# A change to a kernel

A Trainium2 kernel in Tile for eight cores. Each change is traced through the code before it is run; then its result is given, and at the end why.

## The inputs

From the reference program:

~~~python
D_MODEL = 2048
BATCH = 1
SEQ = 256
DEPTH = 1
N_MIXERS = 2
N_META = 16
CONV_WIDTH = 31
HEAD_DIM = 64
N_HEADS = D_MODEL // HEAD_DIM
N_KV_HEADS = N_HEADS // 8
GROUP = N_HEADS // N_KV_HEADS
WINDOW = 128
BLOCK = 128
N_BUCKETS = 32
MAX_DISTANCE = 128
D_FF = ((8 * D_MODEL + 3 * 256 - 1) // (3 * 256)) * 256
QKV_WIDTH = (N_HEADS + 2 * N_KV_HEADS) * HEAD_DIM
RMS_EPS = 1e-6
LN_EPS = 1e-5
NEG_INF = -1e30
kernel_name = 'hybrid_conformer_conv_swa_sink_block'
_drawn_inputs = setup_float32
def setup_float32(seed: int = 0) -> dict:
    key = jax.random.key(0)
    ks = list(jax.random.split(key, 24))
    n_conv = len(range(0, DEPTH, N_MIXERS))
    n_attn = len(range(1, DEPTH, N_MIXERS))
    D, F, H = D_MODEL, D_FF, N_HEADS * HEAD_DIM
    def nrm(k, shape, scale):
        return jax.random.normal(k, shape, jnp.float32) * scale
    def gain(k, shape):
        return 1.0 + nrm(k, shape, 0.02)
    return {
        'x': nrm(ks[0], (BATCH, SEQ, D), 1.0),
        'meta_tokens': nrm(ks[1], (N_META, D), 1.0),
        'rel_bias': nrm(ks[2], (N_BUCKETS, N_HEADS), 0.5),
        'conv_w_in': nrm(ks[3], (n_conv, D, 2 * D), D ** -0.5),
        'conv_b_in': nrm(ks[4], (n_conv, 2 * D), 0.02),
        'conv_w_dw': nrm(ks[5], (n_conv, CONV_WIDTH, D), CONV_WIDTH ** -0.5),
        'conv_b_dw': nrm(ks[6], (n_conv, D), 0.02),
        'conv_ln_g': gain(ks[7], (n_conv, D)),
        'conv_ln_b': nrm(ks[8], (n_conv, D), 0.02),
        'conv_w_out': nrm(ks[9], (n_conv, D, D), D ** -0.5),
        'conv_b_out': nrm(ks[10], (n_conv, D), 0.02),
        'attn_w_qkv': nrm(ks[11], (n_attn, D, QKV_WIDTH), D ** -0.5),
        'attn_b_qkv': nrm(ks[12], (n_attn, QKV_WIDTH), 0.02),
        'attn_sinks': nrm(ks[13], (n_attn, N_HEADS), 0.5),
        'attn_w_o': nrm(ks[14], (n_attn, H, D), H ** -0.5),
        'attn_b_o': nrm(ks[15], (n_attn, D), 0.02),
        'norm_mix_pre': gain(ks[16], (DEPTH, D)),
        'norm_mix_post': gain(ks[17], (DEPTH, D)),
        'norm_ffn_pre': gain(ks[18], (DEPTH, D)),
        'norm_ffn_post': gain(ks[19], (DEPTH, D)),
        'ffn_w_gate': nrm(ks[20], (DEPTH, D, F), D ** -0.5),
        'ffn_w_up': nrm(ks[21], (DEPTH, D, F), D ** -0.5),
        'ffn_w_down': nrm(ks[22], (DEPTH, F, D), F ** -0.5),
    }
def setup_float32(seed=0):
    import zlib
    import numpy as np
    out = dict(_drawn_inputs(seed))
    spreads = {}
    factors = {'conv_b_in': 3.016,
     'conv_ln_g': 2.866,
     'conv_ln_b': 3.44,
     'norm_mix_pre': 3.159,
     'norm_mix_post': 3.411,
     'norm_ffn_pre': 3.412,
     'norm_ffn_post': 17.952,
     'conv_b_dw': 4.245,
     'conv_b_out': 4.488}
    for name, (base, spread) in spreads.items():
        noise = np.random.default_rng([zlib.crc32(name.encode()), seed]).standard_normal(out[name].shape)
        drawn = base * np.exp(spread * noise) if base else spread * noise
        out[name] = jnp.asarray(drawn.astype(out[name].dtype))
    for name, factor in factors.items():
        out[name] = (out[name] * factor).astype(out[name].dtype)
    return out
def setup_inputs():
    return {k: jnp.asarray(v).astype(jnp.bfloat16) for k, v in setup_float32(0).items()}
~~~

## The kernel

This version passes the check below.

~~~python
from concourse import mybir
import concourse.bass as bass
C8 = ("core_a", "core_b", "hbm")
BF = mybir.dt.bfloat16
F32 = mybir.dt.float32
ALU = mybir.AluOpType
ACT = mybir.ActivationFunctionType
AXX = mybir.AxisListType.X
E = mybir.EngineType
D = 2048
KT = 16
OWN = 256
FF = 704
W = 31
RMS_EPS = 1e-6
LN_EPS = 1e-5
PARTS = ((0, 384), (384, FF))
def input_shard_spec():
    return {
        "conv_w_dw": (None, None, C8),
        "conv_b_dw": (None, C8),
        "conv_ln_g": (None, C8),
        "conv_ln_b": (None, C8),
        "conv_w_out": (None, None, C8),
        "conv_b_out": (None, C8),
        "norm_mix_post": (None, C8),
        "norm_ffn_pre": (None, C8),
        "ffn_w_gate": (None, None, C8),
        "ffn_w_up": (None, None, C8),
        "ffn_w_down": (None, C8, None),
    }
def kernel(tc, ins, outs):
    nc = tc.nc
    groups = [list(range(8))]
    with tc.sbuf_pool(name="cst", bufs=1) as cst, tc.sbuf_pool(name="wk", bufs=2) as wk, tc.psum_pool(
        name="pacc", bufs=6
    ) as pacc, tc.psum_pool(name="pt", bufs=2) as pt:
        def sb(name, shape, dt=BF):
            return cst.tile(shape, dt, name=name)
        stg = [sb(f"stg{h}", [128, 8, 2, 6], F32) for h in range(2)]
        actg = [[sb(f"actg{h}{m}", [128, 8, 128]) for m in range(2)] for h in range(2)]
        s1g = [sb(f"s1g{h}", [128, 8], F32) for h in range(2)]
        s2g = [sb(f"s2g{h}", [128, 8], F32) for h in range(2)]
        htg = [[sb(f"htg{h}{m}", [128, 8, 128]) for m in range(2)] for h in range(2)]
        hres = [sb(f"hres{h}", [128, OWN]) for h in range(2)]
        rsa = sb("rsa", [128, 8, OWN])
        rsg = [sb(f"rsg{n}", [128, 512]) for n in range(3)] + [sb(f"rsg{n}", [128, OWN]) for n in (3, 4)]
        fin = [sb(f"fin{h}", [128, 8, OWN]) for h in range(2)]
        xnb = [sb(f"xnb{m}", [128, 8, 128]) for m in range(2)]
        sxg = sb("sxg", [128, 8], F32)
        every = stg + s1g + s2g + hres + fin + xnb + [sxg]
        for h in range(2):
            every += actg[h] + htg[h]
        every += rsg + [rsa]
        idf = sb("idf", [128, 128], F32)
        nc.gpsimd.memset(idf[:], 0.0)
        nc.gpsimd.affine_select(
            out=idf[:], in_=idf[:], compare_op=ALU.not_equal, fill=1.0, base=0,
            pattern=[[-1, 128]], channel_multiplier=1,
        )
        with tc.manual_schedule(engines={E.PE, E.Activation, E.DVE, E.Pool, E.SP}), tc.collective(
            replica_groups=groups, shared_outs=[t[:] for t in every], sems=34
        ) as cc:
            free = iter(cc.sems)
            def send(dst, src, **how):
                s = next(free)
                inc = cc.remote_dma_broadcast_einops(dst, src, remote_sem=s, **how)
                cc.wait_inc(s, inc, acquire=[dst])
            x = ins["x"][0]
            xt = [sb(f"xt{q}", [128, 512]) for q in range(4)]
            xm = sb("xm", [128, OWN])
            cva = sb("cva", [16, 128])
            cvb = sb("cvb", [12, 128])
            wdw = sb("wdw", [W + 1, OWN])
            brow = sb("brow", [128, OWN])
            nc.sync.dma_start(out=cva[:], in_=ins["norm_mix_pre"][0].rearrange("(k p) -> k p", p=128))
            nc.scalar.dma_start(out=xt[0][:], in_=x[0:128, 0:512])
            nc.sync.dma_start(out=xt[1][:], in_=x[0:128, 512:1024])
            nc.scalar.dma_start(out=xm[:], in_=ins["meta_tokens"][:, :].rearrange("t (j c) -> (t j) c", j=8))
            nc.scalar.dma_start(out=xt[2][:], in_=x[0:128, 1024:1536])
            nc.scalar.dma_start(out=xt[3][:], in_=x[0:128, 1536:2048])
            nc.gpsimd.dma_start(out=wdw[0:W, :], in_=ins["conv_w_dw"][0])
            nc.gpsimd.dma_start(out=wdw[W : W + 1, :], in_=ins["conv_b_dw"][:, :])
            for v, i in (("conv_ln_g", 2), ("conv_ln_b", 4), ("norm_ffn_pre", 6)):
                nc.gpsimd.dma_start(out=cvb[i : i + 2, :], in_=ins[v][0].rearrange("(k p) -> k p", p=128))
            pid = nc.sync.partition_id()
            warm = sb("warm", [128, 256])
            nc.vector.memset(warm[:], 1.0)
            act_warm = sb("act_warm", [128, 2], F32)
            nc.vector.memset(act_warm[:], 0.0)
            nhalf = sb("nhalf", [128, 2], F32)
            nc.vector.memset(nhalf[:], -0.5)
            nc.scalar.activation(out=act_warm[:, 0:1], in_=act_warm[:, 1:2], func=ACT.Silu)
            wps = pt.tile([128, 256], F32, name="wps", tag="t")
            def warmup(n):
                for _ in range(n):
                    nc.tensor.matmul(wps[:], lhsT=warm[:, 0:128], rhs=warm[:], start=True, stop=True)
            warmup(9)
            up = sb("up", [128, 2, 30 + 272])
            at = [sb(f"at{h}", [128, 6, 128]) for h in range(2)]
            nc.vector.memset(up[:, :, 0:30], 0.0)
            for h in range(2):
                nc.vector.memset(at[h][64:128, 5, :], 0.0)
            nc.vector.memset(brow[:].bitcast(F32), 0.0)
            idb = sb("idb", [128, 128])
            nc.vector.tensor_copy(idb[:], idf[:])
            mk = sb("mk", [128, 64])
            nc.vector.tensor_tensor(out=mk[:], in0=idf[:, 0:64], in1=idf[:, 64:128], op=ALU.add)
            two = sb("two", [128, 128])
            nc.vector.memset(two[:], 2.0)
            wi = [sb(f"wi{c}", [128, 4, 2, OWN]) for c in range(4)]
            win = ins["conv_w_in"][0].rearrange("(kt p) (h n) -> p kt h n", p=128, h=2)
            bin_ = ins["conv_b_in"][0].rearrange("(h n) -> h n", h=2)
            for c in range(4):
                for h in range(2):
                    nc.sync.dma_start(
                        out=wi[c][:, :, h, :], in_=win[:, 4 * c : 4 * c + 4, h, bass.ds(pid * OWN, OWN)]
                    )
                if c == 1:
                    own = bass.ds(pid * OWN, OWN)
                    for i, src in ((0, bin_[1, own]), (10, bin_[0, own]), (8, ins["norm_mix_pre"][0, own])):
                        nc.sync.dma_start(out=cvb[i : i + 2, :], in_=src.rearrange("(k p) -> k p", p=128))
            xo = [sb(f"xo{h}", [128, OWN]) for h in range(2)]
            nc.sync.dma_start(out=xo[1][:], in_=x[128:256, bass.ds(pid * OWN, OWN)])
            wo = sb("wo", [128, KT, OWN])
            wos = ins["conv_w_out"][0].rearrange("(kt p) n -> p kt n", p=128)
            gmp = sb("gmp", [128, OWN])
            wg = [sb(f"wg{k}", [128, FF]) for k in range(KT)]
            wu = [sb(f"wu{k}", [128, FF]) for k in range(KT)]
            gfp = sb("gfp", [128, OWN])
            wd = sb("wd", [128, 6, D])
            wds = ins["ffn_w_down"][0]
            stream = []
            for c in range(4):
                stream.append((wo[:, 4 * c : 4 * c + 4, :], wos[:, 4 * c : 4 * c + 4, :]))
            stream.append((xo[0][:], x[0:128, bass.ds(pid * OWN, OWN)]))
            stream.append((gmp[:], ins["norm_mix_post"][0:1, :].broadcast_to([128, OWN])))
            for k in range(KT):
                m, r = k // 8, k % 8
                rows = slice(256 * r + 128 * m, 256 * r + 128 * m + 128)
                stream.append((wg[k][:], ins["ffn_w_gate"][0][rows, :]))
                stream.append((wu[k][:], ins["ffn_w_up"][0][rows, :]))
            stream.append((gfp[:], ins["norm_ffn_post"].rearrange("o (g c) -> o g c", g=8).broadcast_to([16, 8, OWN])))
            for n in range(4):
                cs_ = slice(512 * n, 512 * n + 512)
                for k in (0, 2):
                    stream.append(
                        (wd[:, k : k + 2, cs_], wds[128 * k : 128 * k + 256, cs_].rearrange("(k p) n -> p k n", p=128))
                    )
                stream.append((wd[:, 4, cs_], wds[512:640, cs_]))
                stream.append((wd[0:64, 5, cs_], wds[640:FF, cs_]))
            stream = iter(stream)
            def load(n, gate):
                for i in range(n):
                    nxt = next(stream, None)
                    if nxt is None:
                        return
                    d = nc.sync.dma_start(out=nxt[0], in_=nxt[1])
                    if i == 0 and gate is not None:
                        tc.add_manual_dep(
                            d.ins,
                            gate.ins.name,
                            mybir.DependencyInfo(mybir.DependencyClass.Sync, mybir.DependencyReason.DATA),
                            reason="weights after the exchange",
                        )
            def rpow(dst, v):
                nc.gpsimd.tensor_tensor(out=dst, in0=v, in1=nhalf[:, 0:1], op=ALU.pow)
            def mean_eps(src, scale, eps, n):
                v = wk.tile([128, 1], F32, name="v")
                j = wk.tile([128, 8], F32, name="vj")
                nc.vector.tensor_scalar(
                    out=j[:, 0:n], in0=src, scalar1=scale, scalar2=eps, op0=ALU.mult, op1=ALU.add, accum_out=v[:]
                )
                return v
            def affine1(src, scale, eps):
                v = wk.tile([128, 1], F32, name="v1")
                nc.vector.tensor_scalar(out=v[:], in0=src, scalar1=scale, scalar2=eps, op0=ALU.mult, op1=ALU.add)
                return v
            junk_a = sb("junk_a", [128, 512])
            junk_v = sb("junk_v", [128, 512])
            xn = sb("xn", [128, KT, 144])
            gpre = sb("gpre", [128, 16], F32)
            cvt = sb("cvt", [128, 12], F32)
            hbig, lng, lnb, gffn = cvt[:, 0:2], cvt[:, 2:4], cvt[:, 4:6], cvt[:, 6:8]
            gown, bia = cvt[:, 8:10], cvt[:, 10:12]
            dwt = sb("dwt", [128, 2, W + 1])
            dg = [sb(f"dg{m}", [128, W + 1, 64]) for m in range(2)]
            def dg_pool(m, i):
                p = slice(64 * i, 64 * i + 64)
                nc.gpsimd.affine_select(
                    out=dg[m][p], in_=dwt[p, m, :].unsqueeze(2).broadcast_to([64, W + 1, 64]),
                    compare_op=ALU.is_equal, fill=0.0, base=0, pattern=[[0, W + 1], [-1, 64]], channel_multiplier=1,
                )
            def dg_dve(m, lo, hi):
                nc.vector.tensor_tensor(
                    out=dg[m][:, lo:hi], in0=dwt[:, m, lo:hi].unsqueeze(2).broadcast_to([128, hi - lo, 64]),
                    in1=mk[:].unsqueeze(1).broadcast_to([128, hi - lo, 64]), op=ALU.mult,
                )
            sq = sb("sq", [128, 4], F32)
            dgx = [sb(f"dgx{h}", [128, 128]) for h in range(2)]
            def sq_act(q):
                nc.scalar.activation(out=junk_a[:], in_=xt[q][:], func=ACT.Square, accum_out=sq[:, q : q + 1])
            def sq_dve(q):
                nc.vector.scalar_tensor_tensor(
                    out=junk_v[:], in0=xt[q][:], scalar=1.0, in1=xt[q][:],
                    op0=ALU.mult, op1=ALU.mult, accum_out=sq[:, q : q + 1],
                )
            def xpose(q, pool=pt, tag="t"):
                tp = pool.tile([128, 4, 128], BF, name="tp", tag=tag)
                for j in range(4):
                    nc.tensor.transpose(tp[:, j, :], xt[q][:, 128 * j : 128 * j + 128], idb[:])
                return tp
            def evac(q, tp, eng, lo=0, hi=4):
                if eng == "v":
                    nc.vector.tensor_tensor(
                        out=xn[:, 4 * q + lo : 4 * q + hi, 16:144], in0=tp[:, lo:hi, :],
                        in1=gpre[:, 4 * q + lo : 4 * q + hi].unsqueeze(2).broadcast_to([128, hi - lo, 128]),
                        op=ALU.mult,
                    )
                else:
                    for j in range(lo, hi):
                        nc.scalar.activation(
                            out=xn[:, 4 * q + j, 16:144], in_=tp[:, j, :], func=ACT.Copy,
                            scale=gpre[:, 4 * q + j : 4 * q + j + 1],
                        )
            def dwt_t(m):
                dwt_p = pt.tile([128, W + 1], BF, name="dwt_p", tag="t")
                nc.tensor.transpose(dwt_p[:], wdw[:, 128 * m : 128 * m + 128], idb[0 : W + 1, 0 : W + 1])
                nc.vector.tensor_scalar(
                    out=dwt[:, m, :], in0=dwt_p[:], scalar1=0.5, scalar2=None, op0=ALU.mult
                )
            gp_p = pt.tile([128, 16], BF, name="gp_p", tag="t")
            nc.tensor.transpose(gp_p[:], cva[:], idb[0:16, 0:16])
            nc.vector.tensor_copy(gpre[:], gp_p[:])
            t0_ = xpose(0, pacc, "acc")
            evac(0, t0_, "v")
            t1_ = xpose(1, pacc, "acc")
            evac(1, t1_, "a")
            tpm = pt.tile([128, 2, 128], BF, name="tpm", tag="t")
            for m in range(2):
                nc.tensor.transpose(tpm[:, m, :], xm[:, 128 * m : 128 * m + 128], idb[:])
            for m in range(2):
                nc.vector.tensor_tensor(
                    out=xn[:].rearrange("p (j m) t -> p m j t", m=2)[:, m, :, 0:16],
                    in0=tpm[:, m, :].rearrange("p (t j) -> p j t", j=8),
                    in1=gpre[:].rearrange("p (j m) -> p m j", m=2)[:, m, :].unsqueeze(2).broadcast_to([128, 8, 16]),
                    op=ALU.mult,
                )
            t2_ = xpose(2)
            evac(2, t2_, "v")
            wps = pacc.tile([128, 256], F32, name="wps", tag="acc")
            warmup(3)
            dwt_t(0)
            acc = {}
            for q in range(4):
                sq_act(q)
            sm = sb("sm", [128, 1], F32)
            tsm = sb("tsm", [128, 16], F32)
            nc.vector.tensor_reduce(out=tsm[:], in_=idf[:].rearrange("p (t g) -> p t g", g=8), axis=AXX, op=ALU.add)
            same = sb("same", [128, 128], F32)
            nc.vector.tensor_copy(
                same[:].rearrange("p (t g) -> p t g", g=8), tsm[:].unsqueeze(2).broadcast_to([128, 16, 8])
            )
            def s1_alloc(h):
                n = (144, 128)[h]
                acc[h] = [
                    [pacc.tile([128, n], F32, name=f"acc{i}{m}", tag="acc") for m in range(2)] for i in range(2)
                ]
            ORD = (tuple(range(KT)), tuple(range(0, KT, 2)) + tuple(range(1, KT, 2)))
            def s1_mm(h, j, i, m):
                k = ORD[h][j]
                rhs = xn[:, k, :] if h == 0 else xnb[k % 2][:, k // 2, :]
                nc.tensor.matmul(
                    acc[h][i][m][:], lhsT=wi[k // 4][:, k % 4, i, 128 * m : 128 * m + 128],
                    rhs=rhs, start=(j == 0), stop=(j == KT - 1),
                )
            def s1_k(h, js):
                for j in js:
                    for i in range(2):
                        for m in range(2):
                            s1_mm(h, j, i, m)
            def s1_tail(h, js, m):
                for i in (1, 0):
                    for j in js:
                        s1_mm(h, j, i, m)
            NT = (144, 128)
            rb = [sb(f"rb{h}", [128, NT[h]], F32) for h in range(2)]
            gr = [[[sb(f"gr{h}{i}{m}", [128, NT[h]], F32) for m in range(2)] for i in range(2)] for h in range(2)]
            tha = [[[sb(f"tha{h}{i}{m}", [128, NT[h]], F32) for m in range(2)] for i in range(2)] for h in range(2)]
            def glu_scale(h, i, m):
                nc.vector.tensor_tensor(out=gr[h][i][m][:], in0=acc[h][i][m][:], in1=rb[h][:], op=ALU.mult)
            def glu_act(h, i, m):
                if i == 1:
                    nc.scalar.activation(
                        out=tha[h][1][m][:], in_=gr[h][1][m][:], func=ACT.Tanh, bias=hbig[:, m : m + 1], scale=0.5
                    )
                else:
                    nc.scalar.activation(
                        out=tha[h][0][m][:], in_=gr[h][0][m][:], func=ACT.Identity, bias=bia[:, m : m + 1]
                    )
            def glu_part(h, i, m):
                glu_scale(h, i, m)
                glu_act(h, i, m)
            def glu_mul(h, m):
                lo = (30, 174)[h]
                nc.vector.scalar_tensor_tensor(
                    out=up[:, m, lo : lo + NT[h]], in0=tha[h][1][m][:], scalar=1.0, in1=tha[h][0][m][:],
                    op0=ALU.add, op1=ALU.mult,
                )
            cp = {}
            st = [sb(f"st{h}", [128, 2, 6], F32) for h in range(2)]
            def conv(h, m):
                t0 = 16 + 128 * h
                cb = [pacc.tile([128, 128], F32, name=f"cb{i}", tag="acc") for i in range(2)]
                for q in range(16):
                    for i in range(2):
                        p = slice(64 * i, 64 * i + 64)
                        for j in range(2):
                            k = 2 * q + j
                            rhs = up[p, m, t0 + k : t0 + k + 128] if k < W else two[p, :]
                            nc.tensor.matmul(
                                cb[i][64 * j : 64 * j + 64, :], lhsT=dg[m][p, k, :], rhs=rhs,
                                start=(q == 0), stop=(q == 15),
                            )
                return cb
            def conv_ev(h, m, cb):
                ev = [sb(f"ev{h}{m}{i}", [128, 128]) for i in range(2)]
                nc.vector.tensor_copy(ev[0][:], cb[0][:])
                nc.scalar.copy(out=ev[1][:], in_=cb[1][:])
                return ev
            def conv_sum(h, m, ev):
                cp[h, m] = pacc.tile([128, 128], F32, name=f"cp{m}", tag="acc")
                for i in range(2):
                    nc.tensor.matmul(cp[h, m][:, 64 * i : 64 * i + 64], lhsT=ev[i][:], rhs=mk[:], start=True, stop=True)
            def stats(h, m):
                return nc.vector.bn_stats(out=st[h][:, m, :], in_=cp[h, m][:])
            def send_stats(h):
                send(stg[h][:], st[h][:], repeat="R p m j -> S p R m j")
            mvr = {}
            def ln_stats(h):
                mv = sb(f"mv{h}", [128, 2], F32)
                nc.vector.bn_aggr(out=mv[:], in_=stg[h][:])
                v = affine1(mv[:, 1:2], 1.0, LN_EPS)
                rs = sb(f"rs{h}", [128, 1], F32)
                rpow(rs[:], v[:])
                mvr[h] = (mv, rs)
            ys = {}
            def ln_y(h, m):
                mv, rs = mvr[h]
                ys[h, m] = sb(f"y{h}{m}", [128, 128])
                return nc.vector.tensor_scalar(
                    out=ys[h, m][:], in0=cp[h, m][:], scalar1=mv[:, 0:1], scalar2=rs[:],
                    op0=ALU.subtract, op1=ALU.mult,
                )
            def ln_t(h):
                for m in range(2):
                    yp = pt.tile([128, 128], BF, name="yp", tag="t")
                    nc.tensor.transpose(yp[:], ys[h, m][:], idb[:])
                    a = sb(f"a{h}{m}", [128, 128])
                    i = nc.scalar.activation(
                        out=a[:], in_=yp[:], func=ACT.Silu, bias=lnb[:, m : m + 1], scale=lng[:, m : m + 1]
                    )
                    send(actg[h][m][:], a[:], repeat="R p t -> S p R t")
                return i
            po, u2, hb = {}, {}, {}
            def wout_pe(h, m):
                if m == 0:
                    po[h] = pacc.tile([128, OWN], F32, name="po", tag="acc")
                    nc.tensor.matmul(po[h][:], lhsT=warm[:, 0:128], rhs=brow[:], start=True, stop=False)
                for r in range(8):
                    i = nc.tensor.matmul(
                        po[h][:], lhsT=actg[h][m][:, r, :], rhs=wo[:, 2 * r + m, :], start=False,
                        stop=(m == 1 and r == 7),
                    )
                return i
            def wout_post(h):
                j1 = wk.tile([128, OWN], BF, name="j1")
                s1 = sb(f"s1{h}", [128, 1], F32)
                nc.scalar.activation(out=j1[:], in_=po[h][:], func=ACT.Square, accum_out=s1[:])
                send(s1g[h][:], s1[:], repeat="R p o -> S p (R o)")
                u2[h] = sb(f"u2{h}", [128, OWN], F32)
                nc.vector.tensor_tensor(out=u2[h][:], in0=po[h][:], in1=gmp[:], op=ALU.mult)
            r1s = {}
            def h_r1(h):
                v = mean_eps(s1g[h][:], 1.0 / D, RMS_EPS, 8)
                r1s[h] = sb(f"r1{h}", [128, 1], F32)
                rpow(r1s[h][:], v[:])
                hb[h] = sb(f"hb{h}", [128, OWN])
            def h_hb(h, m):
                c = slice(128 * m, 128 * m + 128)
                return nc.vector.scalar_tensor_tensor(
                    out=hb[h][:, c], in0=u2[h][:, c], scalar=r1s[h][:], in1=xo[h][:, c], op0=ALU.mult, op1=ALU.add
                )
            def h_t(h):
                for m in range(2):
                    hp = pt.tile([128, 128], BF, name="hp", tag="t")
                    nc.tensor.transpose(hp[:], hb[h][:, 128 * m : 128 * m + 128], idb[:])
                    hg = sb(f"hg{h}{m}", [128, 128])
                    i = nc.scalar.activation(out=hg[:], in_=hp[:], func=ACT.Copy, scale=gffn[:, m : m + 1])
                    send(htg[h][m][:], hg[:], repeat="R p t -> S p R t")
                return i
            s2 = {}
            def h_rest(h):
                j2 = wk.tile([128, OWN], BF, name="j2")
                s2[h] = sb(f"s2{h}", [128, 1], F32)
                nc.scalar.activation(out=j2[:], in_=hb[h][:], func=ACT.Square, accum_out=s2[h][:])
                send(s2g[h][:], s2[h][:], repeat="R p o -> S p (R o)")
                send(hres[h][:], hb[h][:], rearrange="R (S t) c -> S (t R) c", sizes={"t": 16})
            r2s = {}
            def r2(h):
                v = mean_eps(s2g[h][:], 1.0 / D, RMS_EPS, 8)
                r2s[h] = sb(f"r2{h}", [128, 1], F32)
                rpow(r2s[h][:], v[:])
            pgu = {}
            def gu_mm(h, p, ks):
                lo, hi = PARTS[p]
                if ks[0] == 0:
                    pgu[h, p] = [pacc.tile([128, hi - lo], F32, name=f"pg{j}", tag="acc") for j in range(2)]
                for k in ks:
                    for o, w in zip(pgu[h, p], (wg, wu)):
                        nc.tensor.matmul(
                            o[:], lhsT=htg[h][k // 8][:, k % 8, :], rhs=w[k][:, lo:hi],
                            start=(k == 0), stop=(k == KT - 1),
                        )
            fas = {}
            def gu_act(h, p):
                lo, hi = PARTS[p]
                n = hi - lo
                sg = wk.tile([128, 384], F32, name="sg")
                nc.scalar.activation(out=sg[:, 0:n], in_=pgu[h, p][0][:], func=ACT.Silu, scale=r2s[h][:])
                fas[h, p] = sb(f"fa{h}{p}", [128, n])
                nc.vector.scalar_tensor_tensor(
                    out=fas[h, p][:], in0=pgu[h, p][1][:], scalar=r2s[h][:], in1=sg[:, 0:n],
                    op0=ALU.mult, op1=ALU.mult,
                )
            def gu_t(h, p):
                lo, hi = PARTS[p]
                n = hi - lo
                tp2 = pt.tile([128, 3, 128], BF, name="tp2", tag="t")
                for j in range(3):
                    w_ = min(128, n - 128 * j)
                    nc.tensor.transpose(tp2[0:w_, j, :], fas[h, p][:, 128 * j : 128 * j + w_], idb[:])
                k0, full = lo // 128, n // 128
                nc.vector.tensor_copy(at[h][:, k0 : k0 + full, :], tp2[:, 0:full, :])
                if n % 128:
                    nc.scalar.copy(out=at[h][0 : n % 128, k0 + full, :], in_=tp2[0 : n % 128, full, :])
            dba = sb("dba", [128, D])
            def down_a(n):
                pd = [pacc.tile([128, 256], F32, name=f"pd{i}", tag="acc") for i in range(2)]
                for k in range(6):
                    for i in range(2):
                        nc.tensor.matmul(
                            pd[i][:], lhsT=at[0][:, k, :], rhs=wd[:, k, 512 * n + 256 * i : 512 * n + 256 * i + 256],
                            start=(k == 0), stop=(k == 5),
                        )
                nc.scalar.copy(out=dba[:, 512 * n : 512 * n + 256], in_=pd[0][:])
                nc.vector.tensor_copy(dba[:, 512 * n + 256 : 512 * n + 512], pd[1][:])
            def send_a():
                send(rsa[:], dba[:], rearrange="R (S t) (g c) -> S (t g) R c", sizes={"t": 16, "g": 8})
            def sum_a():
                pf[0] = sb("pfa", [128, OWN], F32)
                nc.vector.tensor_reduce(
                    out=pf[0][:], in_=rsa[:].rearrange("p r c -> p c r"), axis=AXX, op=ALU.add
                )
            def down_b(n):
                pd = [pacc.tile([128, 256], F32, name=f"pd{i}", tag="acc") for i in range(2)]
                for k in range(6):
                    for i in range(2):
                        nc.tensor.matmul(
                            pd[i][:], lhsT=at[1][:, k, :], rhs=wd[:, k, 512 * n + 256 * i : 512 * n + 256 * i + 256],
                            start=(k == 0), stop=(k == 5),
                        )
                db = sb(f"db{n}", [128, 512])
                nc.scalar.copy(out=db[:, 0:256], in_=pd[0][:])
                nc.vector.tensor_copy(db[:, 256:512], pd[1][:])
                send(rsg[n][:], db[:], rearrange="R (S t) c -> S (R t) c", sizes={"t": 16})
            def down_last(i):
                pd = [pacc.tile([128, 128], F32, name=f"pe{j}", tag="acc") for j in range(2)]
                for k in range(6):
                    for j in range(2):
                        c = 1536 + 256 * i + 128 * j
                        nc.tensor.matmul(
                            pd[j][:], lhsT=at[1][:, k, :], rhs=wd[:, k, c : c + 128], start=(k == 0), stop=(k == 5),
                        )
                db = sb(f"dbl{i}", [128, 256])
                nc.scalar.copy(out=db[:, 0:128], in_=pd[0][:])
                nc.vector.tensor_copy(db[:, 128:256], pd[1][:])
                send(rsg[3 + i][:], db[:], rearrange="R (S t) c -> S (R t) c", sizes={"t": 16})
            pf = {}
            def fin_mm(gs):
                if gs[0] == 0:
                    pf[1] = pt.tile([128, OWN], F32, name="pf", tag="t")
                for g in gs:
                    rhs = rsg[g // 2][:, 256 * (g % 2) : 256 * (g % 2) + 256] if g < 6 else rsg[g - 3][:]
                    nc.tensor.matmul(
                        pf[1][:], lhsT=sel[:, g].rearrange("p t g -> p (t g)"), rhs=rhs,
                        start=(g == 0), stop=(g == 7),
                    )
            s3s, fgs = {}, {}
            def fin_sq(h):
                j3 = wk.tile([128, OWN], BF, name="j3")
                s3s[h] = sb(f"s3{h}", [128, 1], F32)
                nc.scalar.activation(out=j3[:], in_=pf[h][:], func=ACT.Square, accum_out=s3s[h][:])
                fgs[h] = sb(f"fg{h}", [128, OWN], F32)
                nc.vector.tensor_tensor(out=fgs[h][:], in0=pf[h][:], in1=gfp[:], op=ALU.mult)
            def fin_end(h):
                ps = pt.tile([128, 1], F32, name="ps", tag="t")
                nc.tensor.matmul(ps[:], lhsT=same[:], rhs=s3s[h][:], start=True, stop=True)
                v = affine1(ps[:], 1.0 / D, RMS_EPS)
                r3 = sb(f"r3{h}", [128, 1], F32)
                rpow(r3[:], v[:])
                fo = sb(f"fo{h}", [128, OWN])
                nc.vector.scalar_tensor_tensor(
                    out=fo[:], in0=fgs[h][:], scalar=r3[:], in1=hres[h][:], op0=ALU.mult, op1=ALU.add
                )
                na = (1, 4)[h]
                for a in range(na):
                    ps_ = slice(128 // na * a, 128 // na * (a + 1))
                    send(fin[h][ps_], fo[ps_], repeat="R p c -> S p R c")
                    if h == 1:
                        fin_store(h, a)
            def fin_store(h, a):
                na = (1, 4)[h]
                eng = (nc.sync, nc.scalar)[a % 2]
                return eng.dma_start(
                    out=outs[0][0, 128 * h : 128 * h + 128, :].rearrange(
                        "(r a t) (g c) -> a (t g) r c", a=na, t=16 // na, g=8
                    )[a],
                    in_=fin[h][128 // na * a : 128 // na * (a + 1)],
                )
            load(3, None)
            s1_alloc(0)
            def sm_meta():
                nc.vector.scalar_tensor_tensor(
                    out=junk_v[:, 0:OWN], in0=xm[:], scalar=1.0, in1=xm[:], op0=ALU.mult, op1=ALU.mult,
                    accum_out=sm[:],
                )
            def s1_c(c, i, ms=(0, 1)):
                for j in range(4 * c, 4 * c + 4):
                    for m in ms:
                        s1_mm(0, j, i, m)
            s1_c(0, 0)
            t3_ = xpose(3)
            evac(3, t3_, "v")
            dwt_t(1)
            dg_pool(0, 0)
            sm_meta()
            s1_c(0, 1)
            nc.scalar.dma_start(out=brow[0:1, :], in_=ins["conv_b_out"][:, :])
            s1_c(1, 0)
            pm = pt.tile([128, 1], F32, name="pm", tag="t")
            nc.tensor.matmul(pm[:], lhsT=same[:], rhs=sm[:], start=True, stop=True)
            v2 = sb("v2", [128, 2], F32)
            r2x = sb("r2x", [128, 2], F32)
            nc.vector.tensor_scalar(
                out=v2[:, 1:2], in0=pm[:], scalar1=1.0 / D, scalar2=RMS_EPS, op0=ALU.mult, op1=ALU.add
            )
            j4 = sb("j4", [128, 4], F32)
            nc.vector.tensor_scalar(
                out=j4[:], in0=sq[:], scalar1=1.0 / D, scalar2=RMS_EPS, op0=ALU.mult, op1=ALU.add,
                accum_out=v2[:, 0:1],
            )
            nc.gpsimd.tensor_tensor(out=r2x[:], in0=v2[:], in1=nhalf[:], op=ALU.pow)
            dg_pool(0, 1)
            dg_dve(1, 0, 16)
            s1_c(1, 1)
            cv_p = pt.tile([128, 12], BF, name="cv_p", tag="t")
            nc.tensor.transpose(cv_p[:], cvb[:], idb[0:12, 0:12])
            nc.vector.tensor_scalar(out=cvt[:, 0:2], in0=cv_p[:, 0:2], scalar1=0.5, scalar2=None, op0=ALU.mult)
            nc.vector.tensor_copy(cvt[:, 2:12], cv_p[:, 2:12])
            zm = sb("zm", [128, 16])
            nc.vector.tensor_scalar(
                out=zm[:], in0=tsm[:], scalar1=r2x[:, 1:2], scalar2=0.125, op0=ALU.mult, op1=ALU.mult
            )
            nc.vector.tensor_scalar(out=dgx[0][:], in0=idb[:], scalar1=r2x[:, 0:1], scalar2=None, op0=ALU.mult)
            dg_dve(1, 16, 32)
            s1_c(2, 0)
            rb_p = pt.tile([128, 144], F32, name="rb_p", tag="t")
            nc.tensor.matmul(rb_p[:, 0:16], lhsT=warm[:, 0:128], rhs=zm[:], start=True, stop=True)
            nc.tensor.matmul(rb_p[:, 16:144], lhsT=warm[:, 0:128], rhs=dgx[0][:], start=True, stop=True)
            nc.scalar.copy(out=rb[0][:], in_=rb_p[:])
            s1_c(2, 1)
            s1_c(3, 0)
            glu_part(0, 0, 0)
            glu_scale(0, 0, 1)
            s1_c(3, 1, (0,))
            glu_part(0, 1, 0)
            glu_act(0, 0, 1)
            s1_c(3, 1, (1,))
            glu_scale(0, 1, 1)
            glu_mul(0, 0)
            glu_act(0, 1, 1)
            glu_mul(0, 1)
            xp = pt.tile([128, 2, 128], BF, name="xp", tag="t")
            for m in range(2):
                nc.tensor.transpose(xp[:, m, :], xo[1][:, 128 * m : 128 * m + 128], idb[:])
            for m in range(2):
                xg = sb(f"xg{m}", [128, 128])
                g = nc.scalar.activation(out=xg[:], in_=xp[:, m, :], func=ACT.Copy, scale=gown[:, m : m + 1])
                send(xnb[m][:], xg[:], repeat="R p t -> S p R t")
            load(3, g)
            sx = sb("sx", [128, 1], F32)
            nc.scalar.activation(out=junk_a[:, 0:OWN], in_=xo[1][:], func=ACT.Square, accum_out=sx[:])
            send(sxg[:], sx[:], repeat="R p o -> S p (R o)")
            cb0 = conv(0, 0)
            cb1 = conv(0, 1)
            ev0 = conv_ev(0, 0, cb0)
            ev1 = conv_ev(0, 1, cb1)
            conv_sum(0, 0, ev0)
            stats(0, 0)
            vx = mean_eps(sxg[:], 1.0 / D, RMS_EPS, 8)
            rx = sb("rx", [128, 1], F32)
            rpow(rx[:], vx[:])
            conv_sum(0, 1, ev1)
            g = stats(0, 1)
            send_stats(0)
            load(3, g)
            s1_alloc(1)
            s1_k(1, range(0, 4))
            nc.vector.tensor_scalar(out=dgx[1][:], in0=idb[:], scalar1=rx[:], scalar2=None, op0=ALU.mult)
            nc.gpsimd.memset(wd[64:128, 5, :].bitcast(F32), 0.0)
            rb_p = pt.tile([128, 128], F32, name="rb_p", tag="t")
            nc.tensor.matmul(rb_p[:], lhsT=warm[:, 0:128], rhs=dgx[1][:], start=True, stop=True)
            nc.scalar.copy(out=rb[1][:], in_=rb_p[:])
            ln_stats(0)
            ln_y(0, 0)
            ln_y(0, 1)
            s1_k(1, range(4, 11))
            g = ln_t(0)
            load(5, g)
            tsel = sb("tsel", [128, 16], F32)
            nc.vector.tensor_reduce(
                out=tsel[:], in_=idf[:].rearrange("p (r t) -> p t r", t=16), axis=AXX, op=ALU.add
            )
            sel = sb("sel", [128, 8, 16, 8])
            nc.gpsimd.memset(sel[:], 0.0)
            for g in range(8):
                nc.gpsimd.tensor_copy(sel[:, g, :, g], tsel[:])
            s1_tail(1, range(11, 16), 0)
            glu_part(1, 1, 0)
            glu_part(1, 0, 0)
            s1_tail(1, range(11, 16), 1)
            glu_part(1, 1, 1)
            glu_mul(1, 0)
            glu_part(1, 0, 1)
            glu_mul(1, 1)
            wout_pe(0, 0)
            g = wout_pe(0, 1)
            wout_post(0)
            load(4, g)
            cb0 = conv(1, 0)
            cb1 = conv(1, 1)
            ev0 = conv_ev(1, 0, cb0)
            ev1 = conv_ev(1, 1, cb1)
            conv_sum(1, 0, ev0)
            stats(1, 0)
            conv_sum(1, 1, ev1)
            g2 = stats(1, 1)
            send_stats(1)
            load(2, g2)
            h_r1(0)
            h_hb(0, 0)
            h_hb(0, 1)
            g = h_t(0)
            load(5, g)
            h_rest(0)
            def gu0(ks):
                for k in ks:
                    for p in range(2):
                        gu_mm(0, p, [k])
            gu0(range(0, 5))
            ln_stats(1)
            ln_y(1, 0)
            ln_y(1, 1)
            g = ln_t(1)
            load(5, g)
            gu0(range(5, 9))
            wout_pe(1, 0)
            g = wout_pe(1, 1)
            wout_post(1)
            load(3, g)
            h_r1(1)
            gu0(range(9, 13))
            h_hb(1, 0)
            h_hb(1, 1)
            g = h_t(1)
            load(100, g)
            h_rest(1)
            r2(0)
            gu0(range(13, 16))
            r2(1)
            gu_act(0, 0)
            gu_act(0, 1)
            gu_mm(1, 0, range(0, 5))
            gu_t(0, 0)
            gu_mm(1, 0, range(5, 9))
            gu_t(0, 1)
            gu_mm(1, 0, range(9, 16))
            gu_act(1, 0)
            gu_mm(1, 1, range(0, 6))
            gu_t(1, 0)
            gu_mm(1, 1, range(6, 16))
            gu_act(1, 1)
            down_a(0)
            gu_t(1, 1)
            down_a(1)
            down_a(2)
            down_a(3)
            send_a()
            down_b(0)
            down_b(1)
            sum_a()
            fin_sq(0)
            down_b(2)
            down_last(0)
            fin_end(0)
            down_last(1)
            fin_store(0, 0)
            fin_mm(range(0, 8))
            fin_sq(1)
            fin_end(1)
~~~

## The check

Each version is built for the chip and then run in the instruction-level simulator with its race detector on. The run must end, and the outputs must be finite and agree with the reference within bounds. A version can fail by a data race, a semaphore race, a deadlock, NaN or inf, wrong values, a read of memory that it has not written, or a refusal by the build. The simulator fills memory that was never written with NaN and refuses most reads of bytes that still belong to an earlier tile. Tile gives a tile its slot at its first write; tiles of one tag take their slots in the order in which the code first writes them, while other ready work may be reordered; a deadlock over slots is found when the kernel is built.

## Change 1, to the kernel above

~~~diff
--- before.py
+++ after.py
@@ -575,21 +575,22 @@
             nc.vector.tensor_scalar(out=dgx[0][:], in0=idb[:], scalar1=r2x[:, 0:1], scalar2=None, op0=ALU.mult)
             dg_dve(1, 16, 32)
             s1_c(2, 0)
+            s1_c(2, 1)
             rb_p = pt.tile([128, 144], F32, name="rb_p", tag="t")
             nc.tensor.matmul(rb_p[:, 0:16], lhsT=warm[:, 0:128], rhs=zm[:], start=True, stop=True)
             nc.tensor.matmul(rb_p[:, 16:144], lhsT=warm[:, 0:128], rhs=dgx[0][:], start=True, stop=True)
             nc.scalar.copy(out=rb[0][:], in_=rb_p[:])
-            s1_c(2, 1)
-            s1_c(3, 0)
-            glu_part(0, 0, 0)
-            glu_scale(0, 0, 1)
-            s1_c(3, 1, (0,))
+            s1_c(3, 1)
             glu_part(0, 1, 0)
-            glu_act(0, 0, 1)
-            s1_c(3, 1, (1,))
-            glu_scale(0, 1, 1)
+            glu_part(0, 1, 1)
+            s1_c(3, 0, (0,))
+            glu_scale(0, 0, 0)
+            nc.gpsimd.tensor_scalar(
+                out=tha[0][0][0][:], in0=gr[0][0][0][:], scalar1=bia[:, 0:1], scalar2=None, op0=ALU.add
+            )
+            s1_c(3, 0, (1,))
+            glu_part(0, 0, 1)
             glu_mul(0, 0)
-            glu_act(0, 1, 1)
             glu_mul(0, 1)
             xp = pt.tile([128, 2, 128], BF, name="xp", tag="t")
             for m in range(2):
@@ -618,7 +619,6 @@
             s1_alloc(1)
             s1_k(1, range(0, 4))
             nc.vector.tensor_scalar(out=dgx[1][:], in0=idb[:], scalar1=rx[:], scalar2=None, op0=ALU.mult)
-            nc.gpsimd.memset(wd[64:128, 5, :].bitcast(F32), 0.0)
             rb_p = pt.tile([128, 128], F32, name="rb_p", tag="t")
             nc.tensor.matmul(rb_p[:], lhsT=warm[:, 0:128], rhs=dgx[1][:], start=True, stop=True)
             nc.scalar.copy(out=rb[1][:], in_=rb_p[:])
@@ -628,6 +628,7 @@
             s1_k(1, range(4, 11))
             g = ln_t(0)
             load(5, g)
+            nc.gpsimd.memset(wd[64:128, 5, :].bitcast(F32), 0.0)
             tsel = sb("tsel", [128, 16], F32)
             nc.vector.tensor_reduce(
                 out=tsel[:], in_=idf[:].rearrange("p (r t) -> p t r", t=16), axis=AXX, op=ALU.add
@@ -649,21 +650,20 @@
             wout_post(0)
             load(4, g)
             cb0 = conv(1, 0)
+            ev0 = conv_ev(1, 0, cb0)
+            h_r1(0)
             cb1 = conv(1, 1)
-            ev0 = conv_ev(1, 0, cb0)
+            h_hb(0, 0)
+            h_hb(0, 1)
+            g = h_t(0)
             ev1 = conv_ev(1, 1, cb1)
             conv_sum(1, 0, ev0)
             stats(1, 0)
             conv_sum(1, 1, ev1)
             g2 = stats(1, 1)
+            h_rest(0)
             send_stats(1)
-            load(2, g2)
-            h_r1(0)
-            h_hb(0, 0)
-            h_hb(0, 1)
-            g = h_t(0)
-            load(5, g)
-            h_rest(0)
+            load(7, g)
             def gu0(ks):
                 for k in ks:
                     for p in range(2):
~~~

### Trace

1. The diff, in order.
 (a) `s1_c(2, 1)` moves above the `rb_p` matmuls: PE order, `acc[0][1][*]`, tag "t".
 (b) Chunk 3 runs i=1 first (both m), then i=0 m=0, then i=0 m=1. The `glu_part`/`glu_scale` calls follow that order: `gr`, `tha`, `rb`, `acc[0]`.
 (c) `glu_act(0, 0, 0)`, an ACT Identity with bias, becomes `nc.gpsimd.tensor_scalar` into `tha[0][0][0]`.
 (d) The `wd[64:128, 5, :]` memset moves on Pool from before the second `rb_p` to after `ln_t(0)` and `load(5, g)`.
 (e) `conv_ev(1, 0, cb0)` and `h_r1(0)` move between the two convs. `h_hb(0, *)` and `h_t(0)` move before `conv_ev(1, 1, cb1)`. `h_rest(0)` moves before `send_stats(1)`. Touched: tags "acc", "t", "v", "vj", "j2" and the order of sends.
 (f) `load(2, g2)` and `load(5, g)` become `load(7, g)`.

2. (a) and (b): does every accumulation group still run j=0..15 once, with start first and stop last? `s1_mm` uses `start=(j == 0), stop=(j == KT - 1)`. For i=1: `s1_c(0,1)` j 0-3, `s1_c(1,1)` 4-7, `s1_c(2,1)` 8-11, `s1_c(3,1)` 12-15, each for m=0 and 1. For i=0, chunks 0 to 2 run with both m; then `s1_c(3, 0, (0,))` gives 12-15 for m=0 and `s1_c(3, 0, (1,))` gives 12-15 for m=1. Each of four groups has 16 matmuls. The four tiles are 144 fp32 = 576 bytes, one bank each, so interleaving cannot clear another group's bits; the Trainium skill's PSUM page limits the clear to the written bank. Complete.

3. Are all `glu_scale` reads placed after their stop? (0,1,0) and (0,1,1) follow `s1_c(3, 1)`. (0,0,0) follows `s1_c(3, 0, (0,))`. `glu_part(0, 0, 1)` follows `s1_c(3, 0, (1,))`. `rb[0]` is written by `nc.scalar.copy(out=rb[0][:], in_=rb_p[:])` before all of them. The tag "t" order stays cv_p, rb_p, xp: `s1_c` allocates nothing there.

4. Could in-order queues wait in a ring here? PE: chunk 2, rb_p, chunk 3 i=1, chunk 3 i=0. `rb_p` needs `zm` and `dgx[0]` (DVE), which need `r2x` (Pool pow), which needs `v2` (DVE) from `pm` and `sq`. All precede in their queues. The `rb_p` slot needs an earlier "t" tile free: `pm`'s reader is the `v2` op, `cv_p`'s are the two `cvt` ops, all earlier on DVE. ACT: rb copy, Tanh m=0, Tanh m=1, Identity (0,0,1). DVE: scales (1,0), (1,1), (0,0), (0,1), then both `glu_mul`. Every edge points to earlier work. No ring.

5. (c): is the new Pool operation legal and equal in value? Operands: `gr[0][0][0]` [128,144] F32 in SBUF, `bia[:, 0:1]` from `cvt` F32 in SBUF, output `tha[0][0][0]` F32 in SBUF. No PSUM operand, so the ban on GpSimd in PSUM is not met. `bia` is `cvt[:, 10:12]`, written by `nc.vector.tensor_copy(cvt[:, 2:12], cv_p[:, 2:12])`. The replaced op computed Identity(in + bias), scale 1; the new one adds the same bias with `ALU.add` and `scalar2=None`. `glu_act` used `bia[:, m : m + 1]` with m=0: same column. The scalar is [128,1], one per partition, and has the tensor's dtype.

6. Who orders it? Writer of `gr[0][0][0]` is DVE `glu_scale(0, 0, 0)`, printed just before; reader of `tha[0][0][0]` is `glu_mul(0, 0)`, after. `tha[0][0][0]` is no longer written by ACT anywhere else for h=0: the calls left are `glu_part(0,1,0)`, `(0,1,1)`, `(0,0,1)`. So all four `tha[0]` tiles have exactly one writer. Tile draws both cross-engine edges. Pool compute neighbours are `dg_pool(0, 1)` before and `rpow(rx)` after. The first is lane-local, and `rpow(rx)` writes other bytes. The skill's warning about different Q7 cores does not apply, since each partition reads only itself.

7. (d): could `wd[64:128, 5, :]` be read unwritten, or clash with a load? Its readers are `down_a`/`down_b`/`down_last` with `wd[:, k, ...]` at k=5, much later. The stream writes `wd[0:64, 5, cs_]` only, plus k=0..4, so the bytes are disjoint from the memset. Stream index: 4 wo, xo, gmp, 32 wg/wu, gfp = 39 entries before the first wd load. Loads issued by the new place: 3+3+3+5 = 14. Thus even the wd loads come later in the code. The bitcast is 2048 bf16 = 1024 F32, an even width. Closed.

8. (e), PSUM slots of "acc": first writes on PE in order are acc[1] x4, po0, cb0 x2, cb1 x2, cp10, cp11, then pgu. The moved lines allocate only hp in "t", so this order is unchanged. At cb1: po0 at most 1, cb0 2, cb1 2 = 5 of 6, with acc[1] consumed by the glu calls before `wout_pe(0, 0)`. At cp10 the sixth slot serves; at cp11, cb0 has been freed by `conv_ev(1, 0, cb0)`, and po0 by `wout_post(0)`. In "t", hp twice follows the two yp of `ln_t(0)`, whose readers are ACT Silu earlier.

9. Can the earlier `h_r1(0)` on DVE block something that it needs? It waits for `s1g[0]`, sent in `wout_post(0)` from ACT Square of `po[0]`. That needs `wout_pe(0, *)`, all before conv(1,0) on PE. ACT's Square stands before `conv_ev(1, 0)`'s copy. Every core sends `s1` before any later point, so no cross-core ring. `conv(1, 1)` on PE needs `up`, `dg[1]` and slots, none of which sits behind `h_r1(0)` on DVE: `glu_mul(1, 1)` is earlier.

10. Then `h_hb(0, *)` needs `r1s[0]` (Pool pow), `u2[0]` (DVE, in `wout_post`), `xo[0]`. `xo[0]` is stream index 4, within the first 3+3 loads; `gmp` is index 5. PE transposes hp after conv(1,1); ACT scales into hg, then copies `ev[1]` of cb1; DVE copies `ev[0]` after `h_hb`. PE `conv_sum(1, 0)` waits for ev0, already issued. The chain DVE h_hb → PE hp → ACT hg → ACT ev1 → PE conv_sum(1,1) is forward only.

11. Sends: does the new order break semaphore matching? Each send takes `s = next(free)` and waits with `cc.wait_inc(s, inc, acquire=[dst])`. The number of sends is unchanged. `htg[0][0]`, `htg[0][1]`, `s2g[0]`, `hres[0]` now come before `stg[1]`, identically in the one program all eight cores run. No semaphore is shared. `send_stats(1)` still follows both `stats(1, m)`, and `ln_stats(1)` still follows it. `h_rest(0)` reads `hb[0]`, complete after both `h_hb`. Its sources, `s2` and `hb`, are not rewritten later.

12. Scratch tags: "v"/"vj" are used in order vx, h_r1(0), h_r1(1), r2(0), r2(1), unchanged; `ln_stats(1)` uses "v1". j2 is used first in `h_rest(0)`, as before.

13. (f): which `g` gates? `g = h_t(0)` returns the last hg activation; `conv_ev`, `conv_sum` and `stats` do not rebind it. `g2` is now only unused. Total loads by `gu0(range(0, 5))`: 3+3+3+5+4+7 = 25, minus the 6 leading entries = 19, so wg/wu for k=0..8 plus wg[9] precede the reads of k=0..4. Next 5 more reach 24, k up to 11, for `gu0(range(5, 9))`. Then 3 more, and `load(100, g)` before `gu0(range(13, 16))`. `gu0(range(9, 13))` needs k=12: 27 entries give 13 pairs, k=0..12, plus wg[13]. Just enough, as the total did not change. SP waits for the hg activation, which waits on no load issued behind that gate.

14. Weighing. No fault was met. The riskiest new access is the Pool add into `tha[0][0][0]`; it is closed by its F32 SBUF operands and by `glu_scale(0, 0, 0)` before and `glu_mul(0, 0)` after. Next is `h_r1(0)` stalling DVE between the convs, closed because `s1g[0]` depends only on earlier work in every queue. What remains is whether the builder takes a per-partition scalar on a Pool `tensor_scalar`; nothing printed speaks against it. The forecast is a pass.

Verdict before the run: it passes the check (chance of passing: 88 in 100).

### Result

The version passed the check.

## Why change 1 passed

A near version read memory that it had not written, or went out of bounds:

~~~text
concourse.bass_interp.WorkerFailure: Worker process crashed during simulation: 1 (exit code 1), 2 (exit code 1), 4 (exit code 1), 5 (exit code 1), 6 (exit code 1), 7 (exit code 1), 8 (exit code 1)
Worker 1 raised RuntimeError: Attempt to read data for sbuf tensor wu12_243 (id: 88) accessed memory that's uninitialized
(The other workers' errors are in this exception's `raised`, and on stderr.)
~~~

From that version to this one:

~~~diff
--- before.py
+++ after.py
@@ -664,5 +664,5 @@
             h_rest(0)
             send_stats(1)
-            load(5, g)
+            load(7, g)
             def gu0(ks):
                 for k in ks:
~~~

The easiest place to break is the count of weight loads. `load(n, gate)` takes the next `n` entries of one shared stream, so merging `load(2, g2)` and `load(5, g)` is safe only if the merged call still takes at least 6 entries; `load(7, g)` keeps the old total of 7.

Six entries precede the gate and up weights: four of `wo`, then `xo[0]` and `gmp`. The calls before `gu0(range(0, 5))` give 3+3+3+5+4+7 = 25. The later 5 and 3 make 33, leaving 27 weight entries: 13 pairs, k=0 to 12, plus `wg[13]`. `gu0(range(9, 13))` ends at k=12, so it is covered.

The near version had `load(5, g)` there. Its total is 31, leaving 25 weight entries: 12 pairs plus `wg[12]`. The load of `wu[12]` then comes only in `load(100, g)`, printed after `gu0(range(9, 13))`, so that matmul reads a tile with no earlier writer. The message names exactly `wu12_243`, "uninitialized". The earlier groups still had enough, with k=0 to 7 and then k=0 to 10 loaded.

The deciding rule comes from the code and the message: each weight entry's load must be written in the code before the matmul that reads it. What the near version would compute on a chip was not run.

The trace in hindsight. The forecast was right. Step 13 decided it: 25 loads before the first gate and up matmuls, then 5 and 3 more, and 27 weight entries before `gu0(range(9, 13))`, "Just enough, as the total did not change". Those numbers recount correctly and are the ones the near version misses.

Step 6 gives a wrong reason. The Q7 cores are counted from the start partition of the operand, and `dg_pool(0, 1)` starts at partition 64 while the add starts at 0, so "each partition reads only itself" does not show that one core serves a partition in both. What clears the add of the skill's warning is that it shares no bytes with another Pool operation: `gr[0][0][0]` and `bia` are written by DVE, and no other Pool operation touches `tha[0][0][0]`. Step 14 rested on a guess about the builder taking a per-partition scalar in a Pool `tensor_scalar`; the build accepted it, which settles that doubt. It ranked that add as the riskiest access, although the load count had the smallest margin: one entry, `wg[13]`, beyond the last needed.

To carry over. When gated `load(n, ...)` calls on one shared stream are merged or moved, add up the entries issued before each group of matmuls and compare them with the highest index that the group reads, counting the two weights of a pair separately.
